# A change to a kernel

A Trainium2 kernel in Tile for eight cores. Each change is traced through the code before it is run; then its result is given, and at the end why.

## The inputs

From the reference program:

~~~python
D_MODEL = 1024
BATCH = 1
SEQ = 512
DEPTH = 2
GRID_W = 64
CTX_LEN = 256
HG_WIDTH = D_MODEL // 2
HG_HEADS = HG_WIDTH // 128
HG_DK = HG_WIDTH // HG_HEADS
HG_DV = HG_DK
ML_WIDTH = D_MODEL - HG_WIDTH
ML_HEADS = 4
ML_DK = ML_WIDTH // ML_HEADS // 2
ML_DV = ML_WIDTH // ML_HEADS
ML_CONV = 3
MIX_WIDTH = HG_WIDTH + ML_WIDTH
PROJ_DIM = 5 * HG_WIDTH + 2 * ML_HEADS * ML_DK + 2 * ML_WIDTH + 4 * ML_HEADS
CHUNK = 64
D_FF = 2816
N_EXPERTS = 8
TOP_K = 2
D_EXPERT = D_FF // TOP_K
DEEPNORM_ALPHA = (2 * DEPTH) ** 0.25
DEEPNORM_BETA = (8 * DEPTH) ** -0.25
LN_EPS = 1e-5
RMS_EPS = 1e-6
kernel_name = "hgrn2_mlstm_hybrid_dit_moe"
_drawn_inputs = setup_float32
def setup_float32(seed: int = 0) -> dict:
    key = jax.random.key(0)
    ks = jax.random.split(key, 24)
    nrm = jax.random.normal
    f32 = jnp.float32
    n_dense = (DEPTH + 1) // 2
    n_moe = DEPTH // 2
    d_in = D_MODEL ** -0.5
    ig_b = 0.1 * nrm(ks[10], (DEPTH, 2, 1, ML_HEADS), f32)
    fg_b = jnp.linspace(3.0, 6.0, ML_HEADS, dtype=f32) + 0.1 * nrm(ks[11], (DEPTH, 2, 1, ML_HEADS), f32)
    return {
        "x": nrm(ks[0], (BATCH, SEQ, D_MODEL), f32),
        "c": nrm(ks[1], (BATCH, D_MODEL), f32),
        "ctx": nrm(ks[2], (BATCH, CTX_LEN, D_MODEL), f32),
        "c_ctx": nrm(ks[3], (D_MODEL,), f32),
        "w_ada": 0.5 * d_in * nrm(ks[4], (DEPTH, D_MODEL, 6 * D_MODEL), f32),
        "b_ada": 0.02 * nrm(ks[5], (DEPTH, 6 * D_MODEL), f32),
        "w_in": d_in * nrm(ks[6], (DEPTH, D_MODEL, PROJ_DIM), f32),
        "ml_conv_w": (ML_CONV ** -0.5) * nrm(ks[7], (DEPTH, ML_CONV, 2 * ML_HEADS * ML_DK), f32),
        "ml_conv_b": 0.02 * nrm(ks[8], (DEPTH, 2 * ML_HEADS * ML_DK), f32),
        "hg_lower_bound": 0.1 * nrm(ks[9], (DEPTH, 2, HG_WIDTH), f32),
        "ml_gate_bias": jnp.concatenate([ig_b, fg_b], axis=2),
        "hg_norm": 1.0 + 0.05 * nrm(ks[12], (DEPTH, HG_HEADS, HG_DV), f32),
        "ml_norm": 1.0 + 0.05 * nrm(ks[13], (DEPTH, ML_HEADS, ML_DV), f32),
        "w_out": DEEPNORM_BETA * (MIX_WIDTH ** -0.5) * nrm(ks[14], (DEPTH, MIX_WIDTH, D_MODEL), f32),
        "ln_g": 1.0 + 0.05 * nrm(ks[15], (DEPTH, 2, D_MODEL), f32),
        "ln_b": 0.02 * nrm(ks[16], (DEPTH, 2, D_MODEL), f32),
        "ffn_w_gate_up": d_in * nrm(ks[17], (n_dense, D_MODEL, 2 * D_FF), f32),
        "ffn_w_down": DEEPNORM_BETA * (D_FF ** -0.5) * nrm(ks[18], (n_dense, D_FF, D_MODEL), f32),
        "router_w": d_in * nrm(ks[19], (n_moe, D_MODEL, N_EXPERTS), f32),
        "router_b": 0.01 * nrm(ks[20], (n_moe, N_EXPERTS), f32),
        "moe_w_gate_up": d_in * nrm(ks[21], (n_moe, N_EXPERTS, D_MODEL, 2 * D_EXPERT), f32),
        "moe_w_down": DEEPNORM_BETA * (D_EXPERT ** -0.5) * nrm(ks[22], (n_moe, N_EXPERTS, D_EXPERT, D_MODEL), f32),
    }
def setup_float32(seed=0):
    import zlib
    import numpy as np
    out = dict(_drawn_inputs(seed))
    spreads = {}
    factors = {'ctx': 6.237,
     'c_ctx': 4.363,
     'b_ada': 4.366,
     'ml_conv_b': 8.0,
     'hg_lower_bound': 23.779,
     'hg_norm': 8.0,
     'ml_norm': 8.0,
     'router_b': 47.431}
    for name, (base, spread) in spreads.items():
        noise = np.random.default_rng([zlib.crc32(name.encode()), seed]).standard_normal(out[name].shape)
        drawn = base * np.exp(spread * noise) if base else spread * noise
        out[name] = __import__('jax').numpy.asarray(drawn.astype(out[name].dtype))
    for name, factor in factors.items():
        out[name] = (out[name] * factor).astype(out[name].dtype)
    return out
def setup_inputs():
    return {k: jnp.asarray(v).astype(jnp.bfloat16) for k, v in setup_float32(0).items()}
~~~

## The kernel

This version passes the check below. Parts that the changes do not touch are left out, as marked.

~~~python
import contextlib
import ml_dtypes
import numpy as np
import concourse.bass as bass
import concourse.tile as tile
from concourse import mybir
F32 = mybir.dt.float32
BF = mybir.dt.bfloat16
U8 = mybir.dt.uint8
ALU = mybir.AluOpType
AF = mybir.ActivationFunctionType
RG = [list(range(8))]
ALPHA = 4.0 ** 0.25
LN_EPS = 1e-5
RMS_EPS = 1e-6
T = 768
LN32 = float(np.log(32.0))
MASKED = (1, 2, 4, 8)
SCAN = (
# ... lines 20 to 45 stand in the diff
    mybir.EngineType.PE,
    mybir.EngineType.Activation,
    mybir.EngineType.DVE,
    mybir.EngineType.Pool,
    mybir.EngineType.SP,
}
DIRECT = (16, 32, 64)
def input_shard_spec():
    return {
        "w_ada": (None, None, ("core_a", "core_b", "hbm")),
        "b_ada": (None, ("core_a", "core_b", "hbm")),
        "hg_lower_bound": (None, "hbm", ("core_a", "core_b")),
        "ml_gate_bias": (None, "hbm", None, ("core_a", "core_b")),
        "moe_w_gate_up": (None, ("core_a", "core_b", "hbm"), None, None),
        "moe_w_down": (None, ("core_a", "core_b", "hbm"), None, None),
    }
def _consts(nc):
    eye = np.eye(128, dtype=np.float32)
    own = np.zeros((128, 128), np.float32)
    part = 0
    for nts in ((0, 1), (2, 3, 4, 5)):
        for ab in range(2):
            for nt in nts:
                for q in range(8):
                    own[part, 16 * nt + 8 * ab + (7 - q if ab else q)] = 1.0
                    part += 1
    gath = np.zeros((2, 128, 128), np.float32)
    for r in range(8):
        for ab in range(2):
            for q in range(8):
                n = 127 - 8 * r - q if ab else 8 * r + q
                gath[0, 16 * r + 8 * ab + q, n] = 1.0
                gath[1, 16 * r + 8 * ab + q, 127 - n] = 1.0
    perm = np.stack([np.stack([eye, gath[0]], 1), np.stack([eye[::-1], gath[1]], 1)]).astype(ml_dtypes.bfloat16)
    fixed = np.stack([eye, own], 1).astype(ml_dtypes.bfloat16)
    i = np.arange(128)
    masks = [np.eye(128, dtype=np.uint8)]
    for h in MASKED + DIRECT:
        same = (i[:, None] // (2 * h)) == (i[None, :] // (2 * h))
        jf = (i[:, None] % (2 * h)) < h
        isec = (i[None, :] % (2 * h)) >= h
        masks.append((same & jf & isec).astype(np.uint8))
    masks = masks[:5] + [masks[5] | masks[6] | masks[7]]
    masks = np.stack(masks, 1)
    upper = (i[:, None] <= i[None, :]).astype(np.float32)
    neg = np.where(i[:, None] <= i[None, :], 0.0, -1e30).astype(np.float32)
    sel = np.zeros((8, 128, 8), np.float32)
    for p in range(8):
        sel[p, :, p] = 1.0
    qs = np.ones((128, 1), np.float32)
    qs[:64] = 0.125
    f32c = np.concatenate([eye, upper, neg, qs], 1)
    dsel = np.zeros((2, 128, 2), np.float32)
    dsel[0, :, 0] = 1.0
# ... lines 100 to 108 left out
def kernel(tc, ins, outs):
# ... lines 110 to 119 left out
    with es:
        P1 = es.enter_context(tc.tile_pool(name="consts", bufs=1))
# ... lines 122 to 129 left out
        V, S, G, TE, SP = nc.vector, nc.scalar, nc.gpsimd, nc.tensor, nc.sync
# ... lines 131 to 141 left out
        def vcopy(o, i):
            V.tensor_copy(o, i)
        def scopy(o, i):
# ... lines 145 to 149 left out
        S.dma_start(out=vrA[0:8, :], in_=ins["c"][0].rearrange("(k p) -> k p", p=128))
        fx = P1.tile([128, 2, 128], BF, name="fx")
        SP.dma_start(out=fx[:], in_=c_fixed[:, :, :])
        S.dma_start(out=vrA[16:28, :], in_=ins["b_ada"][:, :].rearrange("l (k p) -> (l k) p", p=128))
# ... lines 154 to 161 left out
        S.dma_start(out=pm4[:], in_=c_perm[bass.ds(d, 1), :, :, :].rearrange("o p x f -> (o p) x f"))
        perms, idb, ownp = (pm4[:, 0, :], pm4[:, 1, :]), fx[:, 0, :], fx[:, 1, :]
        vrB = P1.tile([90, 128], BF, name="vrB")
        G.dma_start(out=vrB[0:32, :], in_=ins["ln_g"][:, :, :].rearrange("l i (k p) -> (l i k) p", p=128))
        G.dma_start(out=vrB[32:64, :], in_=ins["ln_b"][:, :, :].rearrange("l i (k p) -> (l i k) p", p=128))
        G.dma_start(out=vrB[64:72, :], in_=ins["hg_norm"][:, :, :].rearrange("l h p -> (l h) p"))
        G.dma_start(out=vrB[72:80, :], in_=ins["ml_norm"][:, :, :].rearrange("l h p -> (l h) p"))
        G.dma_start(out=vrB[80:82, :], in_=ins["hg_lower_bound"][:, 0, :])
        cw = ins["ml_conv_w"][:, :, :].rearrange("l t (s c) -> (l t) s c", s=2)
        cb = ins["ml_conv_b"][:, :].rearrange("l (s c) -> l s c", s=2)
        G.dma_start(out=vrB[82:88, :].rearrange("r (s c) -> r s c", s=2), in_=cw[:, :, bass.ds(64 * h, 64)])
        G.dma_start(out=vrB[88:90, :].rearrange("r (s c) -> r s c", s=2), in_=cb[:, :, bass.ds(64 * h, 64)])
        ds2 = P1.tile([128, 2], F32, name="ds2")
        G.dma_start(out=ds2[:], in_=c_dsel[bass.ds(d, 1), :, :].rearrange("o p f -> (o p) f"))
# ... lines 176 to 179 left out
        def load_a(l, after=None):
# ... lines 181 to 186 left out
        def load_b(l, wA, wV, after=None):
# ... lines 188 to 201 left out
        def load_g(l, after=None):
# ... lines 203 to 217 left out
        def load_ffn(c, after=None):
# ... lines 219 to 232 left out
        def warm(func, src):
            dm = A.tile([1, 1], F32, name="dm", tag="dm", bufs=4)
            S.activation(dm[:], src, func, bias=epsc[0:1, 0:1], scale=0.0)
# ... lines 236 to 241 left out
        S.activation(sg[:], pva[:, 0:16], AF.Tanh, scale=0.5)
        V.tensor_scalar(sg[:], sg[:], 0.5, 0.5, ALU.mult, ALU.add)
# ... lines 244 to 252 left out
        def mods_send(l):
# ... lines 254 to 259 left out
            V.tensor_tensor(
# ... lines 261 to 263 left out
                ALU.add,
# ... lines 265 to 275 left out
            (recv,) = cc.sems
            inc = cc.remote_dma_broadcast_einops(malls[0][:], mrow0[:], remote_sem=recv, repeat="R p f -> S p R f")
            lwa = load_a(0, mrow0[0:1, 0:1])
            cc.wait_inc(recv, inc, acquire=[malls[0][:]])
        cf = P1.tile([128, 385], F32, name="cf")
        G.dma_start(out=cf[:], in_=c_f32[:, :])
        idf, upper, negm = cf[:, 0:128], cf[:, 128:256], cf[:, 256:384]
        mk = P1.tile([128, 6, 128], U8, name="mk")
        G.dma_start(out=mk[:], in_=c_mask[:, :, :])
        load_b(0, *lwa, malls[0][0:1, 0, 0:1])
        xo = A.tile([96, 1024], BF, name="xo", tag="xo")
        row = 0
        for name, nt in (("ctx", 2), ("x", 4)):
            for off in (8 * pid, (7 - pid) * 8 + 64):
                G.dma_start(
                    out=xo[row : row + 8 * nt, :],
                    in_=ins[name][0].rearrange("(t r) f -> t r f", t=nt)[:, bass.ds(off, 8), :],
                )
                row += 8 * nt
        wG = load_g(0)
        selt = P1.tile([128, 8], F32, name="selt")
        rb = P1.tile([128, 8], BF, name="rb")
        rw = P1.tile([128, 8, 8], BF, name="rw")
        wada.append(chunk("wada1"))
        SP.dma_start(
            out=wada[1][:].rearrange("p (k n) -> p k n", k=8), in_=ins["w_ada"][1].rearrange("(k p) n -> p k n", p=128)
        )
        SP.dma_start(out=selt[:], in_=c_sel[bass.ds(pid, 1), :, :].rearrange("o e f -> (o e) f"))
        SP.dma_start(out=rb[:], in_=ins["router_b"][0].partition_broadcast(128))
        SP.dma_start(out=rw[:], in_=ins["router_w"][0].rearrange("(k p) e -> p k e", p=128))
        wO = load_o(0)
        ffn = [load_ffn(c) for c in range(3)]
        def mcol(l, c, m, k):
            return modc[l][:, c, 8 * m + k : 8 * m + k + 1]
        def mbc(l, c, m, k0, k1, n):
            return modc[l][:, c, 8 * m + k0 : 8 * m + k1].unsqueeze(2).to_broadcast([128, k1 - k0, n])
        hT = A.tile([128, 8, T], BF, name="hT", tag="hT")
        mods_recv(0)
        gbf = P1.tile([128, 2, 2], F32, name="gbf")
        vc = P1.tile([128, 90], F32, name="vc")
        rwf = P1.tile([128, 8, 8], F32, name="rwf")
        upb = P1.tile([128, 128], BF, name="upb")
        oml1 = P1.tile([128, 1], F32, name="oml1")
        kfc = P1.tile([128, 2, 4], F32, name="kfc")
        for x, v in enumerate((-0.25, 0.25, 0.5, 0.5)):
            V.memset(kfc[:, 0, x : x + 1], v)
        hnorm = P1.tile([128, 16], F32, name="hnorm")
        tapc = P1.tile([128, 2, 3], F32, name="tapc")
        tapt = P1.tile([128, 2, 3], F32, name="tapt")
        def column_consts():
            pvc = lv("pvc")
            mm(pvc[:, 0:90], vrB[:], idb[0:90, 0:90], True, True)
            V.tensor_copy(vc[:], pvc[:, 0:90])
# ... lines 329 to 340 stand in the diff
            G.tensor_copy(rwf[:], rw[:])
            G.tensor_copy(upb[:], upper)
            S.activation(oml1[:], oml1[:], AF.Tanh, scale=0.5)
            G.tensor_scalar(oml1[:], oml1[:], 0.5, 0.5, ALU.mult, ALU.add)
            for x, (m_, a_) in enumerate(((-0.25, 0.0), (0.25, 0.0), (0.5, 0.0), (-0.5, 1.0))):
                G.tensor_scalar(kfc[:, 1, x : x + 1], oml1[:], m_, a_, ALU.mult, ALU.add)
            G.tensor_scalar_mul(hnorm[:], vc[:, 64:80], 0.5)
        xrt = A.tile([128, 8, 96], F32, name="xres", tag="xres", bufs=2)
        ho0 = A.tile([128, 8, 96], BF, name="ho", tag="ho")
        xres, ho = xrt[:], ho0[:]
        def own_tokens():
            for half in range(2):
                pxo = ps("pxo")
                for k in range(4):
                    mm(pxo[:, 96 * k : 96 * k + 96], xo[:, 512 * half + 128 * k : 512 * half + 128 * k + 128], ownp[0:96, 0:96], True, True)
# ... lines 356 to 365 stand in the diff
            G.tensor_tensor(ho0[:, :, a:b], tv, mbc(0, c, 0, 0, 8, b - a), ALU.add)
        def lncol(l, i):
            o = (l * 2 + i) * 8
            return vc[:, o : o + 8], vc[:, 32 + o : 40 + o]
        gpr = {}
        def fold(l, i, l2, m_shift, m_scale):
            g, b = lncol(l, i)
            t = P1.tile([128, 2, 2, 8], F32, name=f"gpr{l}{i}")
            G.tensor_tensor(
                t[:, :, 0, :], modc[l2][:, :, 8 * m_scale : 8 * m_scale + 8], g.unsqueeze(1).to_broadcast([128, 2, 8]), ALU.mult
            )
            G.tensor_tensor(
                t[:, :, 1, :], modc[l2][:, :, 8 * m_scale : 8 * m_scale + 8], b.unsqueeze(1).to_broadcast([128, 2, 8]), ALU.mult
            )
            G.tensor_tensor(t[:, :, 1, :], t[:, :, 1, :], modc[l2][:, :, 8 * m_shift : 8 * m_shift + 8], ALU.add)
            gpr[l, i] = t
        def layer_norm(xr, pv, l, m, i, nctx, ntok):
            u = A.tile([128, 8, 96], F32, name="u", tag="t3a")
            ub = A.tile([128, 8, 96], BF, name="ub", tag="mqk")
            us = A.tile([128, 8, 96], BF, name="us", tag="mkT")
            pst = ps("pst")
            for half in range(2):
                k0, k1 = 4 * half, 4 * half + 4
                if nctx:
                    V.tensor_tensor(u[:, k0:k1, 0:nctx], pv[half][:, :, 0:nctx], mbc(l, 1, m, k0, k1, nctx), ALU.mult)
                V.tensor_tensor(
                    u[:, k0:k1, nctx:ntok], pv[half][:, :, nctx:ntok], mbc(l, 0, m, k0, k1, ntok - nctx), ALU.mult
                )
                uv = u[:, k0:k1, 0:ntok]
                V.scalar_tensor_tensor(uv, xr[:, k0:k1, 0:ntok], ALPHA, uv, ALU.mult, ALU.add)
                G.tensor_copy(ub[:, k0:k1, 0:ntok], uv)
                S.activation(us[:, k0:k1, 0:ntok], uv, AF.Square)
            for half in range(2):
                for c, src in ((0, ub), (1, us)):
                    for k in range(4 * half, 4 * half + 4):
                        mm(
                            pst[:, 128 * c : 128 * c + ntok],
                            onesb[:],
                            src[:, k, 0:ntok],
                            c == 0 and k == 0,
                            k == 7,
                            skip_group_check=True,
                        )
            if i == 0:
                busy(8, 512)
            st3 = A.tile([128, 3, 96], F32, name="st3", tag="st3")
            mu, rs, t0 = (st3[:, x, 0:ntok] for x in range(3))
            V.tensor_scalar_mul(mu, pst[:, 0:ntok], 1.0 / 1024)
            V.tensor_tensor(t0, mu, mu, ALU.mult)
            V.scalar_tensor_tensor(t0, pst[:, 128 : 128 + ntok], 1.0 / 1024, t0, ALU.mult, ALU.subtract)
            S.activation(t0, t0, AF.Sqrt, bias=epsc[:, 0:1])
            if (l, i) != (1, 1):
                warm(AF.Tanh, t0[0:1, 0:1])
# ... lines 419 to 434 left out
        def modulated(nt, l, i, nctx, ntok, dt, tag):
# ... lines 436 to 439 left out
            if nctx:
                tmc = A.tile([128, 8, 32], F32, name="tmc", tag="ktok")
                G.tensor_tensor(tmc[:], nt[:, :, 0:nctx], cols(1, 0, 0, 8, nctx), ALU.mult)
                G.tensor_tensor(hm[:, :, 0:nctx], tmc[:], cols(1, 1, 0, 8, nctx), ALU.add)
# ... lines 444 to 446 left out
            V.tensor_tensor(hm[:, 0:5, nctx:ntok], tmp[:], cols(0, 1, 0, 5, nx), ALU.add)
            for k in range(5, 8):
                S.activation(
                    hm[:, k, nctx:ntok],
                    nt[:, k, nctx:ntok],
                    AF.Identity,
                    bias=t[:, 0, 1, k : k + 1],
                    scale=t[:, 0, 0, k : k + 1],
                )
            return hm
        def affine(nt, l, i, ntok):
# ... lines 458 to 461 left out
            G.tensor_tensor(xv, xv, b.unsqueeze(2).to_broadcast([128, 8, ntok]), ALU.add)
            return x2
        xg = None
        for l in range(2):
# ... lines 466 to 472 left out
            GM = ((0, 3), (3, 6)) if l == 0 else ((2, 4), (4, 6))
# ... lines 474 to 487 left out
            def settle(k, part):
# ... lines 489 to 491 left out
                if l:
                    (vcopy if on_v else scopy)(o, i)
                elif on_v:
                    V.tensor_scalar(o, i, mcol(0, 1 - part, 1, k), mcol(0, 1 - part, 0, k), ALU.mult, ALU.add)
                else:
                    S.activation(o, i, AF.Identity, bias=mcol(0, 1 - part, 0, k), scale=mcol(0, 1 - part, 1, k))
# ... lines 498 to 529 left out
            ab, lf, cs, Bc, ac, nac, fl, ngi = (g6[:, x, :] for x in range(8))
# ... lines 531 to 540 left out
            sts = [A.tile([128, 128], F32, name=f"st{x}", tag=f"st{x}") for x in range(2)]
            sv = snd[:].rearrange("p s (y t a q) -> p s y t a q", y=2, t=nto, a=2)
            c0 = 128 * lt0
            def clear():
# ... lines 545 to 548 left out
            def ship(p, y, ga, gb_, engs):
                pv4 = p[:, 0 : 128 * (gb_ - ga)].rearrange("p (t s q) -> p s t q", s=16, q=8)
                o = sv[:, :, y, ga - lt0 : gb_ - lt0]
                engs[0](o[:, :, :, 0, :], pv4[:, 0:8])
                engs[1](o[:, :, :, 1, :], pv4[:, ::-1, :, ::-1][:, 0:8])
            def proj(j, i, part=None):
# ... lines 555 to 560 left out
            def proj_both(j):
# ... lines 562 to 569 left out
            def feat_f():
                for i in range(2):
                    a, b = seg(i)
                    S.activation(sgq[:, a:b], sh["p", 0, i][:, 0 : b - a], AF.Tanh, scale=0.5)
                for i in range(2):
                    a, b = seg(i)
                    V.tensor_scalar(Kf[:, a:b], sgq[:, a:b], kfc[:, l, 0:1], kfc[:, l, 1:2], ALU.mult, ALU.add)
                    S.activation(KB[0][:, a:b], Kf[:, a:b], AF.Copy)
                    V.tensor_scalar(f1[:, a:b], sgq[:, a:b], kfc[:, l, 2:3], kfc[:, l, 3:4], ALU.mult, ALU.add)
            def feat_q():
                sqs = []
                for i in range(2):
                    sq = A.tile([128, 384], F32, name="sq", tag="sq", bufs=2)
                    S.activation(sq[:], sh["p", 1, i][:, 0:384], AF.Tanh, scale=0.5)
                    sqs.append(sq)
                for i in range(2):
                    a, b = seg(i)
                    V.scalar_tensor_tensor(Qf[:, a:b], sqs[i][:], 1.0, sh["p", 1, i][:, 0:384], ALU.add, ALU.mult)
                    S.activation(QB[0][:, a:b], Qf[:, a:b], AF.Copy)
            def fprod():
# ... lines 590 to 599 left out
            def qupd(x):
                if x == 1:
                    V.tensor_tensor(Qf[:, c0:T], Qf[:, c0:T], f1[:, c0:T], ALU.mult)
# ... lines 603 to 606 left out
                s0 = c0 // (2 * hh)
                qv = halves(Qf, hh, 1, c0)
                V.tensor_tensor(qv, qv, fv[:, s0:, 0].unsqueeze(2).to_broadcast([128, nb - s0, hh]), ALU.mult)
            def qcst(x):
                qb = QB[x % 2]
                if x == 1:
                    S.activation(qb[:, c0:T], Qf[:, c0:T], AF.Copy)
                else:
                    hh = 1 << (x - 1)
                    S.activation(halves(qb, hh, 1, c0), halves(Qf, hh, 1, c0), AF.Copy)
            def kbuf(x):
                return KB[max(x - 1, 0) % 3]
            def kstep(x):
# ... lines 620 to 622 left out
                kv = halves(Kf, hh, 0, 0)
                G.tensor_tensor(kv, kv, fv[:, :, 1].unsqueeze(2).to_broadcast([128, nb, hh]), ALU.mult)
# ... lines 625 to 627 left out
                else:
                    hh = 1 << (x - 1)
                    G.tensor_copy(halves(kb, hh, 0, c0), halves(Kf, hh, 0, c0))
            def qcast():
                G.tensor_copy(QB[0][:, c0:T], Qf[:, c0:T])
            def idle():
                busy(6, 512)
            def first_mm(g):
# ... lines 636 to 644 left out
            def levelmm(x):
# ... lines 646 to 665 left out
            def merge(x):
# ... lines 667 to 673 left out
            def gates_mm():
# ... lines 675 to 679 left out
            def chain(x):
                gi, gf = gz[:, :, 0], gz[:, :, 1]
                if x == 0:
                    V.tensor_tensor(
# ... lines 684 to 686 left out
                        ALU.add,
                    )
                    S.activation(ab, gf, AF.Abs)
                    S.activation(ab, ab, AF.Exp, scale=-1.0)
# ... lines 691 to 705 left out
                elif x == 4:
                    V.tensor_copy(Bc, sh["pb"][:, 0:6])
                    V.scalar_tensor_tensor(ac, gz[:, :, 0], -LN32, Bc, ALU.add, ALU.subtract)
                else:
                    V.tensor_sub(fl, sh["pmm"][:, 0:6], Bc)
                    S.activation(fl, fl, AF.Exp)
                    for (ga, gb_), p in zip(GM, sh["pmb"]):
                        n = gb_ - ga
                        S.activation(mneg[:, 128 * ga : 128 * gb_], p[:, 0 : 128 * n], AF.Copy)
            def logsig(x):
                y, u, e, t = nac, ac, fl, Bc
                if x == 0:
                    V.tensor_scalar(y, ab, -0.30685, 1.0, ALU.mult, ALU.add)
# ... lines 719 to 721 left out
                else:
                    V.tensor_tensor(t, e, u, ALU.mult)
                    V.scalar_tensor_tensor(y, t, -1.0, y, ALU.add, ALU.add)
                if x < 2:
                    S.activation(e, y, AF.Exp, scale=-1.0)
                    return
                V.scalar_tensor_tensor(lf, gz[:, :, 1], 0.0, y, ALU.min, ALU.subtract)
                V.memset(cs[:, 0:1], 0.0)
                V.tensor_tensor_scan(cs[:, 1:6], onesf[:, 0:5], lf[:, 0:5], 0.0, ALU.mult, ALU.add)
            def chain_mm(x):
                if x == 0:
# ... lines 733 to 736 left out
                    mm(par, cs, onesf[:], False, True)
                elif x == 5:
                    sh["pb"] = ps("pb")
                    mm(sh["pb"][:, 0:6], upper, lf, True, False)
                    mm(sh["pb"][:, 0:6], onesf[:], cs, False, True)
# ... lines 742 to 744 left out
                else:
# ... lines 746 to 749 left out
                    for ga, gb_ in GM:
# ... lines 751 to 761 left out
            def maskrow(x):
                ga, gb_ = GM[x]
                n = gb_ - ga
                G.tensor_tensor(
# ... lines 766 to 768 left out
                    ALU.add,
                )
            def conv(i):
                a, b = seg(i)
                S.activation(zb[:, a:b], sh["p", 2, i][:, 0 : b - a], AF.Copy)
            def conv_mm(i):
# ... lines 775 to 782 left out
                    mm(zv[:, :, 1:wdt], dg[:, 0, :], iv[:, :, 0 : wdt - 1], False, False, skip_group_check=True)
                    mm(zv[:, :, 0 : wdt - 1], dg[:, 2, :], iv[:, :, 1:wdt], False, True, skip_group_check=True)
            def conv_silu(i):
                a, b = seg(i)
                S.activation(zs[:, a:b], sh["z", i][:, 0 : b - a], AF.Tanh, scale=0.5)
                V.scalar_tensor_tensor(mqk[:, a:b], zs[:, a:b], 1.0, sh["z", i][:, 0 : b - a], ALU.add, ALU.mult)
            def kshift(i):
                a, b = seg(i)
                p = ps("pmk")
                mm(p[0:64, 0:384], idb[:, 64:128], mqk[:, a:b], True, True)
                sh["mk", i] = p
            def kshift_copy(i):
                a, b = seg(i)
                S.activation(mkT[:, a:b], sh["mk", i][0:64, 0:384], AF.Copy)
            def vals(lt):
                pv = sh["pv", lt] = ps("pv")
                for k in range(8):
                    mm(pv[:, 0:256], hT[:, k, 128 * lt : 128 * lt + 128], wV[:, k, 0:256], k == 0, k == 7)
            def vals_copy(lt):
                S.activation(vt[:, lt, 0:256], sh["pv", lt][:, 0:256], AF.Copy)
            def kt(x):
                ga, gb_ = ((0, 3), (3, 5))[x]
                if x == 0:
                    sh["ktok"] = A.tile([128, 640], BF, name="ktok", tag="ktok")
                ktok, p = sh["ktok"], lv("pkt")
                for lt in range(ga, gb_):
                    mm(p[:, 128 * (lt - ga) : 128 * (lt - ga) + 128], kbuf(8)[:, 128 * lt : 128 * lt + 128], idb, True, True)
                (vcopy if x else scopy)(ktok[:, 128 * ga : 128 * gb_], p[:, 0 : 128 * (gb_ - ga)])
            def kv(x):
                ga, gb_ = ((0, 3), (3, 5))[x]
                p = ps("pds")
                for lt in range(ga, gb_):
                    o = 128 * (lt - ga)
                    mm(p[:, o : o + 128], sh["ktok"][:, 128 * lt : 128 * lt + 128], vt[:, lt, 0:128], True, True)
                    sh["ds", lt] = p[:, o : o + 128]
            def stt(lt):
                st = sts[lt % 2]
                if lt == 0:
                    V.tensor_copy(st[:], sh["ds", 0])
                else:
                    V.scalar_tensor_tensor(
                        st[:], sts[1 - lt % 2][:], sh["ft"][7][:, lt : lt + 1], sh["ds", lt], ALU.mult, ALU.add
                    )
                G.tensor_copy(stb[:, lt, :], st[:])
            def hg_in(x):
                ga, gb_ = GM[x]
                po = sh["poh", x] = lv("poh")
                for lt in range(ga, gb_):
                    o = 128 * (lt - ga)
                    mm(po[:, o : o + 128], vt[:, lt, 0:128], at[:, lt, :], lt == ga, lt == 0, skip_group_check=True)
            def hg_state(x):
                ga, gb_ = GM[x]
                po = sh["poh", x]
                for lt in range(max(ga, 1), gb_):
# ... lines 837 to 843 stand in the diff
                wdt = T - i0
                if j < 2:
                    et = sh["et", j] = A.tile([128, T], F32, name="et", tag="et", bufs=2)
                elif j == 3:
                    et = sh["et", j] = A.tile([128, 512], F32, name="et3", tag="t3a")
                else:
                    et = sh["et", j] = (sgq, None, zs[:, 0:384], zs[:, 384:768])[j - 2]
                bias = ac[:, j : j + 1]
                if j >= lt0:
                    S.activation(et[:, 0:128], mdt[:, 128 * j : 128 * j + 128], AF.Exp, bias=bias)
                    if wdt > 128:
                        S.activation(et[:, 128:wdt], mneg[:, i0 + 128 : T], AF.Exp, bias=bias)
                else:
                    S.activation(et[:, 0:wdt], mneg[:, i0:T], AF.Exp, bias=bias)
            def att_s(j):
                i0 = max(j, lt0) * 128
                wdt = T - i0
                off = sum(m.shape[-1] for m, _ in mat)
                mt = matall[:, off : off + wdt]
                for a in range(0, wdt, 512):
                    b = min(wdt, a + 512)
                    psj = ps("psj")
                    mm(psj[:, 0 : b - a], mkT[:, 128 * j : 128 * j + 128], mqk[0:64, i0 + a : i0 + b], True, True)
                    V.tensor_tensor(mt[:, a:b], psj[:, 0 : b - a], sh["et", j][:, a:b], ALU.mult)
                mat.append((mt, i0))
            def att_o(x):
                ga, gb_ = GM[x]
                n = gb_ - ga
                po = sh["po", x] = ps("po")
                pov = po[:, 0 : 129 * n].rearrange("p (i v) -> p i v", i=n)
                for i in range(ga, gb_):
                    for j in range(i + 1):
                        mt, i0 = mat[j]
                        o = 128 * i - i0
                        mm(pov[:, i - ga, :], mt[:, o : o + 128], vt[:, j, 128:257], j == 0, j == i)
            def att_n(x):
                ga, gb_ = GM[x]
                n = gb_ - ga
                pov = sh["po", x][:, 0 : 129 * n].rearrange("p (i v) -> p i v", i=n)
                dn = A.tile([128, 2, 3], F32, name="dn", tag="dn", bufs=2)
                V.scalar_tensor_tensor(dn[:, 0, 0:n], pov[:, :, 128], -1.0, fl[:, ga:gb_], ALU.mult, ALU.max)
                V.tensor_tensor(dn[:, 0, 0:n], dn[:, 0, 0:n], pov[:, :, 128], ALU.max)
                V.reciprocal(dn[:, 1, 0:n], dn[:, 0, 0:n])
                V.tensor_tensor(
                    otok[:, ga:gb_, :], pov[:, :, 0:128], dn[:, 1, 0:n].unsqueeze(2).to_broadcast([128, n, 128]), ALU.mult
                )
                pt = sh["pt", x] = ps("pt")
# ... lines 891 to 897 stand in the diff
                pgv = sh["pg", y][:, 0:384].rearrange("p (m t) -> p m t", m=4)[:, :, 0:ntok]
                for m in (2 * part, 2 * part + 1):
                    for k in range(8):
                        mm(pgv[:, m, :], wG[:, k, y, 128 * m : 128 * m + 128], ho[:, k, 0:ntok], k == 0, k == 7)
            def og_act(y):
                pgv = sh["pg", y][:, 0:384].rearrange("p (m t) -> p m t", m=4)[:, :, 0:ntok]
                gv = gt[:, 4 * y : 4 * y + 4, 0:ntok]
                nb_ = hnorm[:, 8 * y + 4 * l : 8 * y + 4 * l + 4].unsqueeze(2).to_broadcast([128, 4, ntok])
                S.activation(gv, pgv, AF.Tanh, scale=0.5)
                if y == 0:
                    V.scalar_tensor_tensor(gv, gv, 1.0, pgv, ALU.add, ALU.mult)
                    G.tensor_tensor(gv, gv, nb_, ALU.mult)
                else:
                    V.scalar_tensor_tensor(gv, gv, 1.0, nb_, ALU.add, ALU.mult)
            def mods1():
                if l == 0:
                    sh["mrow1"] = mods_send(1)
            def own():
                if l == 0:
                    own_tokens()
            def own2(c):
                if l == 0:
                    own_mod(c)
            def consts():
                if l == 0:
                    column_consts()
# ... lines 924 to 929 stand in the diff
                if l == 0:
# ... lines 931 to 937 stand in the diff
            def run(steps):
                for step in steps.split():
                    name, *args = step.split(":")
                    ops[name](*(int(x) for x in args))
            run(SCAN[l])
            rcv = A.tile([128, 8, 2 * ntok], BF, name="rcv", tag="et", bufs=2)
# ... lines 944 to 950 stand in the diff
                ffn += [load_ffn(c, g1) for c in range(3, 6)]
                ffn += [load_ffn(c) for c in range(6, 11)]
            else:
                load_moe(3, g1)
                load_moe(4)
                load_moe(5)
            warm(AF.Sqrt, gt[0:1, 7, 0:1])
            y32 = A.tile([128, 8, 96], F32, name="y32", tag="t3c")
            rv = rcv[:].rearrange("p (h d) (y t a q) -> p h d y t a q", d=2, y=2, t=nto, a=2)
            yv = y32[:, :, 0:ntok].rearrange("p (y h) (t a q) -> p y h t a q", y=2, a=2, q=8)
            for y in range(2):
                for a in range(2):
                    eng = V
                    for s, e in ((0, 2), (2, 6)) if l == 0 else ((0, 4),):
                        eng.tensor_tensor(
                            yv[:, y, :, s:e, a, :], rv[:, :, 0, y, s:e, a, :], rv[:, :, 1, y, s:e, 1 - a, :][:, :, ::-1, :], ALU.add
                        )
            ysq = A.tile([128, 8, 96], BF, name="ysq", tag="otok")
            prc = ps("prc")
            for y in range(2):
                m0, m1 = 4 * y, 4 * y + 4
                S.activation(ysq[:, m0:m1, 0:ntok], y32[:, m0:m1, 0:ntok], AF.Square)
                for m in range(m0, m1):
                    mm(prc[0:ntok, m : m + 1], ysq[:, m, 0:ntok], onesb[:, 0:1], True, True)
            yg = A.tile([128, 8, 96], F32, name="yg", tag="t3b")
            for y in range(2):
                m0, m1 = 4 * y, 4 * y + 4
                V.tensor_tensor(yg[:, m0:m1, 0:ntok], y32[:, m0:m1, 0:ntok], gt[:, m0:m1, 0:ntok], ALU.mult)
            busy(2, 512)
            rsc = A.tile([96, 8], F32, name="rsc", tag="rsc")
            rsh = A.tile([96, 2, 8], BF, name="rsh", tag="rsh")
            S.activation(rsc[0:ntok, :], prc[0:ntok, 0:8], AF.Sqrt, bias=epsc[0:ntok, 1:2], scale=1.0 / 128)
            V.reciprocal(rsc[0:ntok, :], rsc[0:ntok, :])
            V.tensor_copy(rsh[0:ntok, 0, :], rsc[0:ntok, :])
            V.tensor_tensor(rsh[0:ntok, 1, :], rsc[0:ntok, :], rsh[0:ntok, 0, :], ALU.subtract)
            yb = A.tile([128, 8, 96], BF, name="yb", tag="at")
            for y in range(2):
                m0, m1 = 4 * y, 4 * y + 4
                pr = ps("pr")
                prv = pr[:, 0:384].rearrange("p (m t) -> p m t", m=4)[:, :, 0:ntok]
                for m in range(4):
                    for x in range(2):
                        mm(
                            prv[:, m, :],
                            rsh[0:ntok, x, m0 + m : m0 + m + 1].to_broadcast([ntok, 128]),
                            idb[0:ntok, 0:ntok],
                            x == 0,
                            x == 1,
                        )
                V.tensor_tensor(yb[:, m0:m1, 0:ntok], yg[:, m0:m1, 0:ntok], prv, ALU.mult)
            pxs = [ps("px") for _ in range(2)]
            pxv = [p[:, 0:384].rearrange("p (m t) -> p m t", m=4) for p in pxs]
            for mh in range(2):
                for kh in range(2):
                    for m in range(4 * mh, 4 * mh + 4):
                        for k in range(4 * kh, 4 * kh + 4):
                            mm(
                                pxv[m // 4][:, m % 4, 0:ntok],
                                wO[kh][:, k - 4 * kh, 128 * m : 128 * m + 128],
                                yb[:, k, 0:ntok],
                                k == 0 and m % 4 == 0,
                                k == 7,
# ... lines 1013 to 1018 stand in the diff
                pfv = [p[:, 0:384].rearrange("p (m t) -> p m t", m=4) for p in pfo]
                acts = {}
                def up(c):
                    gu, _ = ffn[c]
                    pgu = lv("pgu")
                    pguv = pgu[:, 0:384].rearrange("p (g m t) -> p g m t", g=2, m=2)
                    for g in range(2):
                        for m in range(2):
                            for k in range(8):
                                mm(pguv[:, g, m, :], gu[:, k, g, 128 * m : 128 * m + 128], h2[:, k, :], k == 0, k == 7)
                    sl = A.tile([128, 2, 96], F32, name="sl", tag="sl", bufs=2)
                    S.activation(sl[:], pguv[:, 0], AF.Tanh, scale=0.5)
                    ac2 = A.tile([128, 2, 96], BF, name="ac2", tag="ac2", bufs=2)
                    V.scalar_tensor_tensor(sl[:], sl[:], 1.0, pguv[:, 0], ALU.add, ALU.mult)
                    V.scalar_tensor_tensor(ac2[:], sl[:], 0.5, pguv[:, 1], ALU.mult, ALU.mult)
                    acts[c] = ac2
                def down(c):
                    _, wd = ffn[c]
                    for m in range(8):
                        for k in range(2):
                            mm(
                                pfv[m // 4][:, m % 4, :],
                                wd[:, k, 128 * m : 128 * m + 128],
                                acts[c][:, k, :],
                                c == 0 and k == 0 and m % 4 == 0,
                                c == 10 and k == 1,
                                skip_group_check=True,
                            )
                up(0)
                x1 = affine(nt, 0, 0, ntok)
                lwa = load_a(1, x1[0:1, 0, 0:1])
                load_b(1, *lwa)
                for c in range(1, 11):
                    up(c)
                    down(c - 1)
                    if c == 1:
                        mown1 = sh["mrow1"]
                        with tc.collective(replica_groups=RG, shared_outs=[malls[1][:]], sems=1) as cc:
                            (recv,) = cc.sems
                            inc = cc.remote_dma_broadcast_einops(
                                malls[1][:], mown1[:], remote_sem=recv, repeat="R p f -> S p R f"
                            )
                            cc.wait_inc(recv, inc, acquire=[malls[1][:]])
                    if c == 8:
                        mods_recv(1)
                        fold(0, 1, 1, 0, 1)
                        fold(1, 0, 1, 3, 4)
                warm(AF.Sqrt, acts[10][0:1, 0, 0:1])
                down(10)
                xg = [
                    A.tile([128, 6, 512], BF, name="xg0", tag="xt"),
                    FW.tile([128, 6, 512], BF, name="xg1", tag="ch"),
                ]
                xsend = A.tile([96, 1024], BF, name="xsend", tag="xo")
                with tc.collective(replica_groups=RG, shared_outs=[x_[:] for x_ in xg], sems=2) as cc:
# ... lines 1074 to 1076 left out
                    for half in range(2):
# ... lines 1078 to 1081 left out
                        (vcopy if half else scopy)(xsend[:, fs], ptk[0:96, :])
# ... lines 1083 to 1114 left out
            else:
# ... lines 1116 to 1123 left out
                for half in range(2):
# ... lines 1125 to 1127 left out
                    if half == 0:
                        scopy(hsend[:, 0:512], ptk[0:64, :])
                busy(10, 512)
                lg = A.tile([64, 8], F32, name="lg", tag="lg")
                V.tensor_tensor(lg[:], plg[0:64, 0:8], rb[0:64, :], ALU.add)
# ... lines 1133 to 1137 left out
                vcopy(hsend[:, 512:1024], ptk[0:64, :])
# ... lines 1139 to 1141 left out
                S.activation(cb_[:], lg[:], AF.Tanh, scale=1.0, bias=nsum[:])
                V.tensor_scalar(cb_[:], cb_[:], 0.5, 0.5, ALU.mult, ALU.add)
# ... lines 1144 to 1146 left out
                hs = big[:, 4096:6144].rearrange("p (k n) -> p k n", k=8)
# ... lines 1148 to 1162 left out
                V.tensor_reduce(wtk, cg[:], mybir.AxisListType.X, ALU.add)
# ... lines 1164 to 1181 left out
                def moe_block(s0, ns):
# ... lines 1183 to 1189 left out
                    for kk in range(4):
# ... lines 1191 to 1195 left out
                        (scopy if kk % 2 else vcopy)(
                            hs[:, 2 * kk : 2 * kk + 2, 0:ns], pg[:, 0 : 2 * ns].rearrange("p (k n) -> p k n", k=2)
                        )
                    pds_ = {}
                    def eup(m):
                        gu, _ = moe[m // 2]
                        c0 = 128 * (m % 2)
                        pg = lv("pgm")
                        for g in range(2):
                            for k in range(8):
                                mm(pg[:, ns * g : ns * g + ns], gu[:, k, g, c0 : c0 + 128], hs[:, k, 0:ns], k == 0, k == 7)
                        sl = A.tile([128, 256], F32, name="slm", tag="sq", bufs=2)
                        S.activation(sl[:, 0:ns], pg[:, 0:ns], AF.Tanh, scale=0.5)
                        V.scalar_tensor_tensor(sl[:, 0:ns], sl[:, 0:ns], 1.0, pg[:, 0:ns], ALU.add, ALU.mult)
                        V.scalar_tensor_tensor(actm[:, m, 0:ns], sl[:, 0:ns], 0.5, pg[:, ns : 2 * ns], ALU.mult, ALU.mult)
                    def edown(m):
                        _, wd = moe[m // 2]
                        for st in range(nst):
                            for f in range(2):
                                if m == 0:
                                    pds_[st, f] = ps("pdn")
                                mm(
                                    pds_[st, f][:],
                                    actm[:, m, 128 * st : 128 * st + 128],
# ... lines 1220 to 1226 left out
                    for st in range(nst):
                        for t in range(4):
                            for x in range(2):
                                mm(
                                    pw[:, st : st + 1],
                                    oh[:, t, 128 * st : 128 * st + 128],
# ... lines 1233 to 1238 left out
                    for st in range(nst):
                        pt = ps("pot")
                        for t in range(4):
                            mm(pt[:, 128 * t : 128 * t + 128], oh[:, t, 128 * st : 128 * st + 128], idb, True, True)
                        scopy(oht[:, st, :], pt[:])
# ... lines 1244 to 1247 left out
                    for st in range(nst):
                        S.activation(ysl[:, st, 0:512], pds_[st, 0][:], AF.Copy, scale=wsl[:, st : st + 1])
                        V.tensor_scalar_mul(ysl[:, st, 512:1024], pds_[st, 1][:], wsl[:, st : st + 1])
                    for f in range(8):
                        pd = lv("pso")
                        for st in range(nst):
                            mm(pd[:], ysl[:, st, 128 * f : 128 * f + 128], oht[:, st, :], st == 0, st == nst - 1)
                        pdv = pd[:].rearrange("p (t r q) -> p r t q", t=4, r=8)
                        mv = moh[f // 4][:, :, f % 4, :].rearrange("p r (t q) -> p r t q", t=4)
                        if s0 == 0:
                            (scopy if f % 2 else vcopy)(mv, pdv)
                        else:
                            V.tensor_tensor(mv, mv, pdv, ALU.add)
# ... lines 1261 to 1297 left out
                with tc.collective(replica_groups=RG, shared_outs=[xf[:]], sems=2) as cc:
                    incs = []
                    for half in range(2):
# ... lines 1301 to 1304 left out
                        for a in range(2):
                            nva = ntv[:, k0:k1, a, :, ::-1] if a else ntv[:, k0:k1, a]
                            V.tensor_tensor(
# ... lines 1308 to 1310 left out
                                ALU.add,
# ... lines 1312 to 1315 left out
                        (vcopy if half else scopy)(xsend[:, fs], ptk[0:64, :])
# ... lines 1317 to 1335 left out
~~~

## The check

Each version is built for the chip and then run in the instruction-level simulator with its race detector on. The run must end, and the outputs must be finite and agree with the reference within bounds. A version can fail by a data race, a semaphore race, a deadlock, NaN or inf, wrong values, a read of memory that it has not written, or a refusal by the build. The simulator fills memory that was never written with NaN and refuses most reads of bytes that still belong to an earlier tile. Tile gives a tile its slot at its first write; tiles of one tag take their slots in the order in which the code first writes them, while other ready work may be reordered; a deadlock over slots is found when the kernel is built.

## Change 1, to the kernel above

~~~diff
--- before.py
+++ after.py
@@ -20,26 +20,26 @@
     """
 ms K K2 f F pp:1 O z q c:0 qu:1 qk:1 ku:2 proj:2:0 w:0 l0:0 l0:1 qu:2 mg:0 ku:3
 proj:2:1:0 qk:2 w:1 cv:0
-lm:1 proj:2:1:1 qu:3 w:2 mg:1 ku:4
-lm:2 p:0 qk:3 qu:4 mg:2 cm:0 v:0 cv:1 ku:5 O2:0
-lm:3 p:5 c:1 qk:4 qu:5 mg:3 v:1 cs:0 vc:0 cm:1 ku:6 O2:1
-lm:4 p:1 qk:5 qu:6 c:4 mg:4 v:2 vc:1 cs:1 ku:7
-lm:5 c:2 qk:6 qu:7 v:3 p:2 vc:2 k:0 ku:8
-lm:6 c:3 qk:7 qu:8 k:1 v:4 vc:3 kc:0 mr:0 kc:1
-lm:7 mr:1 e:0 s:0 v:5 vc:4 e:1 kt:0 kt:1 s:1 mg:5
-vc:5 kv:0 kv:1 qc e:2 s:2 st:0 st:1 e:3 hi:0 hi:1 st:2 s:3 e:4 st:3 s:4 o:0 e:5 st:4 s:5 hs:0 hs:1 n:0 o:1 hx:0 x:0 hx:1 n:1 x:1
+lm:1 proj:2:1:1 qu:3 w:2 mg:1 D ku:4
+lm:2 p:0 qk:3 qu:4 mg:2 cm:0 v:0 cv:1 ku:5
+lm:3 p:5 c:1 qk:4 qu:5 v:1 p:1 mg:3 cs:0 vc:0 cm:1 ku:6
+lm:4 c:2 qk:5 qu:6 c:4 v:2 p:2 vc:1 mg:4 ku:7
+lm:5 c:3 qk:6 qu:7 v:3 vc:2 cs:1 k:0 mr:0 ku:8
+lm:6 qk:7 qu:8 k:1 kc:0 v:4 vc:3 mr:1 kc:1 e:0
+lm:7 s:0 v:5 vc:4 e:1 mg:5 kt:0 kt:1 s:1
+vc:5 kv:0 kv:1 qc e:2 s:2 st:0 st:1 g:0:0 e:3 hi:0 hi:1 st:2 s:3 g:0:1 e:4 st:3 s:4 o:0 e:5 st:4 s:5 hs:0 hs:1 O2:0 O2:1 g:1:0 o:1 n:0 hx:0 hx:1 g:1:1 n:1 x:0 x:1
 """,
     """
-ms K2 f F pp:1 z q c:0 qu:1 qk:1 ku:2 proj:2:0 w:0 l0:0 l0:1 qu:2 mg:0 ku:3
+ms D f F pp:1 z q c:0 qu:1 qk:1 ku:2 proj:2:0 w:0 l0:0 l0:1 qu:2 mg:0 ku:3
 proj:2:1:0 qk:2 w:1 cv:0
-lm:1 proj:2:1:1 qu:3 w:2 mg:1 ku:4
+lm:1 proj:2:1:1 qu:3 w:2 mg:1  ku:4
 lm:2 p:0 qk:3 qu:4 mg:2 cm:0 v:0 cv:1 ku:5
-lm:3 p:5 c:1 qk:4 qu:5 mg:3 v:1 cs:0 vc:0 cm:1 ku:6
-lm:4 p:1 qk:5 qu:6 c:4 mg:4 v:2 vc:1 cs:1 ku:7
-lm:5 c:2 qk:6 qu:7 v:3 p:2 vc:2 k:0 ku:8
-lm:6 c:3 qk:7 qu:8 k:1 v:4 vc:3 kc:0 mr:0 kc:1
-lm:7 mr:1 e:0 s:0 v:5 vc:4 e:1 kt:0 kt:1 s:1 mg:5
-vc:5 kv:0 kv:1 qc e:2 s:2 st:0 st:1 e:3 hi:0 hi:1 st:2 s:3 e:4 st:3 s:4 o:0 e:5 st:4 s:5 hs:0 hs:1 n:0 o:1 hx:0 x:0 hx:1 n:1 x:1
+lm:3 p:5 c:1 qk:4 qu:5 v:1 p:1 mg:3 cs:0 vc:0 cm:1 ku:6
+lm:4 c:2 qk:5 qu:6 c:4 v:2 p:2 vc:1 mg:4 ku:7
+lm:5 c:3 qk:6 qu:7 v:3 vc:2 cs:1 k:0 mr:0 ku:8
+lm:6 qk:7 qu:8 k:1 kc:0 v:4 vc:3 mr:1 kc:1 e:0
+lm:7 s:0 v:5 vc:4 e:1 mg:5 kt:0 kt:1 s:1
+vc:5 kv:0 kv:1 qc e:2 s:2 st:0 st:1 g:0:0 e:3 hi:0 hi:1 st:2 s:3 g:0:1 e:4 st:3 s:4 o:0 e:5 st:4 s:5 hs:0 hs:1  g:1:0 o:1 n:0 hx:0 hx:1 g:1:1 n:1 x:0 x:1
 """,
 )
 ORDERED = {
@@ -329,12 +329,9 @@
             V.tensor_copy(gbf[:], gb[:])
             V.tensor_sub(oml1[:], vc[:, 80:81], vc[:, 81:82])
         def tap_consts():
-            for l in range(2):
-                c0, c2 = vc[:, 82 + 3 * l : 83 + 3 * l], vc[:, 84 + 3 * l : 85 + 3 * l]
-                for o, x, y in ((0, c0, c2), (2, c2, c0)):
-                    G.tensor_scalar_mul(tapc[:, l, o : o + 1], x, ds2[:, 0:1])
-                    G.tensor_scalar(tapt[:, l, o : o + 1], y, ds2[:, 1:2], tapc[:, l, o : o + 1], ALU.mult, ALU.add)
-                G.tensor_copy(tapt[:, l, 1:2], vc[:, 83 + 3 * l : 84 + 3 * l])
+            tv = vc[:, 82:88].rearrange("p (l t) -> p l t", l=2)
+            V.tensor_scalar_mul(tapc[:], tv, ds2[:, 0:1])
+            V.scalar_tensor_tensor(tapt[:], tv[:, :, ::-1], ds2[:, 1:2], tapc[:], ALU.mult, ALU.add)
             G.tensor_sub(su6[:], upper[0:6, 0:6], idf[0:6, 0:6])
         su6 = P1.tile([6, 6], F32, name="su6")
         def late_consts():
@@ -356,10 +353,6 @@
                 V.tensor_copy(xrt[:, 4 * half : 4 * half + 4, :], pxo[:, 0:384].rearrange("p (k t) -> p k t", k=4))
         def own_mod(c):
             a, b = ((32, 96), (0, 32))[c]
-            if c == 0:
-                for k in range(8):
-                    S.activation(ho0[:, k, a:b], xrt[:, k, a:b], AF.Identity, bias=mcol(0, 0, 0, k), scale=mcol(0, 0, 1, k))
-                return
             tm = A.tile([128, 8, 64], F32, name="tm", tag="t3c")
             tv = tm[:, :, 0 : b - a]
             G.tensor_tensor(tv, xrt[:, :, a:b], mbc(0, c, 1, 0, 8, b - a), ALU.mult)
@@ -837,7 +830,7 @@
                     o = 128 * (lt - ga)
                     mm(po[:, o : o + 128], stb[:, lt - 1, :], QB[0][:, 128 * lt : 128 * lt + 128], False, True, skip_group_check=True)
             def hg_ship(x):
-                ship(sh["poh", x], 0, *GM[x], (scopy, vcopy))
+                ship(sh["poh", x], 0, *GM[x], (scopy, scopy))
             mat = []
             def att_e(j):
                 i0 = max(j, lt0) * 128
@@ -891,7 +884,7 @@
                 for i in range(ga, gb_):
                     mm(pt[:, 128 * (i - ga) : 128 * (i - ga) + 128], otok[:, i, :], idb, True, True)
             def att_ship(x):
-                ship(sh["pt", x], 1, *GM[x], (scopy, vcopy))
+                ship(sh["pt", x], 1, *GM[x], (scopy, vcopy if x else scopy))
             def og(y, part):
                 if part == 0:
                     sh["pg", y] = ps("pg")
@@ -924,6 +917,7 @@
             def taps():
                 if l == 0:
                     tap_consts()
+            def diags():
                 for x in range(3):
                     G.tensor_scalar_mul(dg[:, x, :], idb, tapt[:, l, x : x + 1])
             def consts2():
@@ -931,7 +925,7 @@
                     late_consts()
                     fold(0, 0, 0, 3, 4)
             ops = dict(
-                proj=proj, f=feat_f, q=feat_q, F=fprod, qu=qupd, qk=qcst, ku=kstep, lm=levelmm, mg=merge, z=gates_mm, ms=clear, c=chain, p=chain_mm, K=consts, K2=taps, K3=consts2, l0=first_mm, qc=qcast, Z=idle, O2=own2, w=logsig, pp=proj_both, mr=maskrow, cv=conv, cm=conv_mm, cs=conv_silu,
+                proj=proj, f=feat_f, q=feat_q, F=fprod, qu=qupd, qk=qcst, ku=kstep, lm=levelmm, mg=merge, z=gates_mm, ms=clear, c=chain, p=chain_mm, K=consts, K2=taps, D=diags, K3=consts2, l0=first_mm, qc=qcast, Z=idle, O2=own2, w=logsig, pp=proj_both, mr=maskrow, cv=conv, cm=conv_mm, cs=conv_silu,
                 k=kshift, kc=kshift_copy, v=vals, vc=vals_copy, kt=kt, kv=kv, st=stt, hi=hg_in, hs=hg_state, hx=hg_ship,
                 e=att_e, s=att_s, o=att_o, n=att_n, x=att_ship, g=og, ga=og_act, M=mods1, O=own,
             )
@@ -944,7 +938,7 @@
             with tc.collective(replica_groups=RG, shared_outs=[rcv[:]], sems=1) as cc:
                 (recv,) = cc.sems
                 inc = cc.remote_dma_broadcast_einops(rcv[:], snd[:], remote_sem=recv, rearrange="R p S f -> S p R f")
-                run("K3 g:0:0 g:0:1 ga:0 g:1:0 g:1:1 ga:1 M")
+                run("K3 ga:0 ga:1")
                 cc.wait_inc(recv, inc, acquire=[rcv[:]])
             g1 = rcv[0:1, 0, 0:1]
             if l == 0:
@@ -1013,6 +1007,7 @@
                                 skip_group_check=True,
                             )
             nt = layer_norm(xres, pxv, l, 2, 0, nctx, ntok)
+            run("M")
             if l == 0:
                 h2 = modulated(nt, 0, 0, nctx, ntok, BF, "ho")
                 pfo = [ps("pfo") for _ in range(2)]
~~~

### Trace

1. Hunks in order.
   - SCAN row 0: `D` is added on the `lm:1` line. `O2:0` and `O2:1` leave the `lm:2` and `lm:3` lines for the last line. `g:0:0`, `g:0:1`, `g:1:0` and `g:1:1` enter the last line. The `p`, `c`, `mr`, `e:0` and `cs:1` steps move.
   - SCAN row 1: the same, with `ms D` in place of `ms K2`, and no `O2`.
   - `tap_consts`: three VectorE column forms replace GpSimd ones, on `tapc`, `tapt` and `vc[:, 82:88]`.
   - `own_mod`: the ScalarE branch for c == 0 is gone, so both values of c go through `tm` (tag `t3c`).
   - `hg_ship` and `att_ship`: copy engines change.
   - `taps` is split and `diags` (`D`) writes `dg`.
   - After the scan, `K3 ga:0 ga:1` remain beside the collective. `M` moves to after `layer_norm`.

2. Taps. The view is `vc[:, 82:88]` seen as [128, 2, 3], so element (l, t) is column 82 + 3l + t. For l = 0 this gives 82, 83, 84 and for l = 1 it gives 85, 86, 87, the old columns. The outer taps become c0·ds0 + c2·ds1 and c2·ds0 + c0·ds1, as before. Is the middle tap still c1? It is now c1·ds0 + c1·ds1. The printed `dsel[0, :, 0] = 1.0` gives c1 for direction 0; the row for direction 1 is in left-out lines. The old outer-tap formula uses the two columns as a selector, and that use is consistent with a one-hot row. Operands: `tapc`, `tapt`, `vc` and `ds2` are all F32 in SBUF, and `ds2[:, 1:2]` is a [128, 1] pointer scalar, which the Trainium skill allows at its own dtype. Both tensor inputs start at partition 0, so the quadrant hazard does not arise.

3. `D` against `cm`. Row 0 runs `K2` on its first line and `D` on the `lm:1` line. The first use of `dg` is `cm:0` on the `lm:2` line. So tapt, then `dg`, then the convolution come in code order. Row 1 runs `D` second, reading `tapt[:, 1, x:x+1]`, which layer 0 wrote for both l. Closed by that order.

4. Gate chain. In row 0, `p:5 c:1 … p:1` stand on the `lm:3` line, then `c:2 … c:4 … p:2` on `lm:4`, then `c:3 … mr:0` on `lm:5` and `mr:1 … e:0` on `lm:6`. `c:4` reads `sh["pb"]`, written by `p:5` before it. `c:3` writes `mneg` and `fl` after `p:2`. `mr:0` and `mr:1` follow `c:3`. `e:0` reads `mneg` and `ac`, both produced earlier. `s:0` needs `mkT` from `kc:0` on the `lm:6` line; `k:1` there follows `cs:1` on `lm:5`. `kt:0` follows `ku:8`. Each producer still precedes its consumer among the printed lines.

5. Ships. `engs[1]` becomes `scopy` for `hg_ship`, and `vcopy if x else scopy` for `att_ship`. Sources are PSUM and the destination is `snd` in SBUF. ScalarE and VectorE both read PSUM, so these operands are legal.

6. The gate matmuls: what does `g:0:0` read in layer 0? `og(0, 0)` opens `sh["pg", 0] = ps("pg")` and runs `mm(pgv[:, m, :], wG[:, k, y, ...], ho[:, k, 0:ntok], ...)` for m = 0, 1 and k = 0..7. At l = 0, `ho` is `ho0[:]`, from `xres, ho = xrt[:], ho0[:]`. The printed writer of `ho0` is `own_mod`, whose last line is `G.tensor_tensor(ho0[:, :, a:b], tv, mbc(0, c, 0, 0, 8, b - a), ALU.add)`. It is reached as `O2:0` for columns 32:96 and `O2:1` for 0:32.

7. Does any earlier step fill those columns? `O` on the first line calls `own_tokens`, which writes `xrt` in its printed body, through `V.tensor_copy(xrt[:, 4 * half : ...])`, and nothing in `ho0`. The old SCAN had `O2:0` on the `lm:2` line and `O2:1` on `lm:3`, both before the post-scan `g:0:0`. The new last line of row 0 reads `... st:0 st:1 g:0:0 e:3 hi:0 hi:1 st:2 s:3 g:0:1 e:4 st:3 s:4 o:0 e:5 st:4 s:5 hs:0 hs:1 O2:0 O2:1 g:1:0 ...`. So `g:0:0` and `g:0:1` are traced before either `O2`.

8. By hand: `g:0:0` issues 16 matmuls over `ho0[:, 0..7, 0:96]`; `g:0:1` issues 16 more for m = 2, 3. At that point none of the 8 × 96 BF columns has a writer. Could the scheduler move `O2` ahead? Dependencies come from the traced order: a later write after a read is an ordering of write after read, so `O2` waits for those matmuls. No read-after-write edge exists to supply the data, and no reordering can legitimately put the writer first. The tile gets its slot only at its first write, which is `O2:0`. `g:1:0` and `g:1:1` do follow `O2` and are sound; only y = 0 is affected.

9. Layer 1 is different: row 1 has no `O2`, and its `ho` is not `ho0` from these lines; its writer is in left-out lines. The fault is in layer 0 regardless.

10. PSUM holding. `pg` for y = 0 stays live from `g:0:0` to `ga:0`, and `pg` for y = 1 joins it, while `po` and `pt` also turn over. At most `pg0`, `pg1`, `po0` and `po1` are live together, then `pt` replaces a freed `po`. The slot count of `ps` is in left-out lines, so nothing is concluded.

11. `M`. `mods_send(1)` now runs after `layer_norm` and before `up(0)`. `mown1 = sh["mrow1"]` is read at `c == 1`, later. For l = 1 `mods1` does nothing. `K3` still precedes `ga:0`, which reads `hnorm`.

12. Weighing. The certain fault is that 32 layer-0 matmuls read the whole of `ho0` before any instruction writes it, on every schedule. The memory is either never written (NaN in the simulator) or still another tile's bytes. A build refusal over a tile with no slot yet is the nearest alternative, and NaN downstream would be a consequence of the same read. The expected failure is a read of unwritten memory.

Verdict before the run: it reads memory that it has not written, or goes out of bounds (chance of passing: 3 in 100).

### Result

The version read memory that it had not written, or went out of bounds.

~~~text
concourse.bass_interp.WorkerFailure: Worker process crashed during simulation: 1 (exit code 1), 2 (exit code 1), 3 (exit code 1), 4 (exit code 1), 5 (exit code 1), 6 (exit code 1), 7 (exit code 1), 8 (exit code 1)
Worker 1 raised RuntimeError: Attempt to read data for sbuf tensor ho_288 (id: 53) accessed memory that's uninitialized
(The other workers' errors are in this exception's `raised`, and on stderr.)
~~~

## Trying a fix

Step 8 found it. Worker 1's line names `ho_288`, which fits the tile `ho0` with `name="ho"`; its unwritten bytes are read by `g:0:0`. The repair must put both `O2` steps before that step; the end of the `lm:3` line is where `O2:1` already took a `t3c` slot.

~~~diff
--- before.py
+++ after.py
@@ -23,10 +23,10 @@
 lm:1 proj:2:1:1 qu:3 w:2 mg:1 D ku:4
 lm:2 p:0 qk:3 qu:4 mg:2 cm:0 v:0 cv:1 ku:5
-lm:3 p:5 c:1 qk:4 qu:5 v:1 p:1 mg:3 cs:0 vc:0 cm:1 ku:6
+lm:3 p:5 c:1 qk:4 qu:5 v:1 p:1 mg:3 cs:0 vc:0 cm:1 ku:6 O2:0 O2:1
 lm:4 c:2 qk:5 qu:6 c:4 v:2 p:2 vc:1 mg:4 ku:7
 lm:5 c:3 qk:6 qu:7 v:3 vc:2 cs:1 k:0 mr:0 ku:8
 lm:6 qk:7 qu:8 k:1 kc:0 v:4 vc:3 mr:1 kc:1 e:0
 lm:7 s:0 v:5 vc:4 e:1 mg:5 kt:0 kt:1 s:1
-vc:5 kv:0 kv:1 qc e:2 s:2 st:0 st:1 g:0:0 e:3 hi:0 hi:1 st:2 s:3 g:0:1 e:4 st:3 s:4 o:0 e:5 st:4 s:5 hs:0 hs:1 O2:0 O2:1 g:1:0 o:1 n:0 hx:0 hx:1 g:1:1 n:1 x:0 x:1
+vc:5 kv:0 kv:1 qc e:2 s:2 st:0 st:1 g:0:0 e:3 hi:0 hi:1 st:2 s:3 g:0:1 e:4 st:3 s:4 o:0 e:5 st:4 s:5 hs:0 hs:1 g:1:0 o:1 n:0 hx:0 hx:1 g:1:1 n:1 x:0 x:1
 """,
     """
~~~

Both column ranges of `ho0`, 32:96 and 0:32, are then written by GpSimd before the first gate matmul, and those matmuls wait for the writes. Two `tm` tiles now use tag `t3c` in succession, both only on GpSimd, at a place where one was used before. The remaining risks are hidden ones: `c:2` now precedes `c:4`, whose left-out body is unseen, and `pg` holds its PSUM slot longer. The build already accepted the latter order. Chance of passing: 85 in 100.

The patched version passed the check.

The run confirms that both `O2` steps before `g:0:0` remove the fault, in the simulator only, since the patched version was not run on a chip. The patch cures it. It gives up the late place of `O2`. Directly before `g:0:0` would order the steps too, but was not run, and left-out users of `t3c` could matter there. The forecast's "whose left-out body" fits `c:2` alone; `c:4`'s body is printed.

## Why change 1 failed

Tile takes dependencies from the traced order: a read traced ahead of every write to its tile gets no edge that supplies the data, and the later write waits behind it. Before the change, `O2:0` on the `lm:2` line, `O2:1` on the `lm:3` line and the gate matmuls after the scan kept the order right.

A chip would be harmed too (not run): the code's order makes TensorE multiply whatever bytes lie in that slot, giving wrong gate values.

The trace in hindsight. The verdict before the run was right, and by the real cause: steps 6 to 8 decide the case and hold.

The counts of step 8 hold: 2 × 8 = 16 matmuls per part, 32 for y = 0.

One count in step 1 is false: the new `tap_consts` has two VectorE instructions, `V.tensor_scalar_mul` and `V.scalar_tensor_tensor`, not three. Nothing rests on it. Step 8's sentence that the slot comes at the first write, `O2:0`, left open whether the build would refuse; step 12 kept that as the nearest alternative. The message settles it: the build went through and the simulator objected.

Step 2 rested on unprinted rows for the direction 1 selector, and step 10 on an unprinted slot count. The patched version keeps the taps and the places of the four `g` steps, so its pass answers both for the simulator. Step 9 left layer 1's writer open; the patch leaves SCAN row 1 as the change wrote it, and the pass shows no fault there.

To carry over. When a schedule string is reordered, list for each moved step the bytes it reads, and check that every write whose value it needs is traced earlier, in the string or in the code before it, separately for each layer. For a moved step that writes, check that the steps which need its values still come later.
